# A change to a kernel

A Trainium2 kernel in Tile for eight cores. Each change is traced through the code before it is run; then its result is given, and at the end why.

## The inputs

From the reference program:

~~~python
D_MODEL = 1024
BATCH = 1
SEQ = 1024
DEPTH = 1
N_MIXERS = 4
GROUP_WIDTH = D_MODEL // N_MIXERS
N_HEADS = 4
HEAD_DIM = GROUP_WIDTH // N_HEADS
CHUNK = 64
CONV_WIDTH = 4
GLA_RANK = 16
GLA_TAU = 16.0
ROPE_BASE = 10000.0
N_GROUPS = 4
EXPERTS_PER_GROUP = 4
N_EXPERTS = N_GROUPS * EXPERTS_PER_GROUP
TOP_K = 2
D_EXPERT = D_MODEL // 2
ALPHA = (2 * DEPTH) ** 0.25
BETA = (8 * DEPTH) ** -0.25
LN_EPS = 1e-5
NORM_EPS = 1e-6
W = GROUP_WIDTH
IN_SPLITS = (W, W, W, W, W, W, W, W, N_HEADS, N_HEADS, W, W, W, W, GLA_RANK, W, W, W, W)
IN_DIM = 16 * W + 2 * N_HEADS + GLA_RANK
kernel_name = "hybrid_parallel_mixer_moe_block"
_first_inputs = setup_float32
_narrow_inputs = setup_float32
~~~

The reference program's inputs, by name, type and shape, before any split over the cores:

~~~text
x: bfloat16 [1, 1024, 1024]
c: bfloat16 [1, 1024]
ada_w: bfloat16 [1, 1024, 6144]
ada_b: bfloat16 [1, 6144]
w_in: bfloat16 [1, 1024, 4120]
mlstm_conv: bfloat16 [1, 4, 512]
mlstm_gate_b: bfloat16 [1, 8]
gla_w2: bfloat16 [1, 16, 256]
gla_b2: bfloat16 [1, 256]
hgrn_lb: bfloat16 [1, 256]
ret_norm: bfloat16 [1, 256]
mlstm_norm: bfloat16 [1, 256]
gla_norm: bfloat16 [1, 256]
hgrn_norm: bfloat16 [1, 256]
w_out: bfloat16 [1, 1024, 1024]
ln1_g: bfloat16 [1, 1024]
ln1_b: bfloat16 [1, 1024]
router_w: bfloat16 [1024, 16]
router_b: bfloat16 [16]
exp_w1: bfloat16 [1, 16, 1024, 512]
exp_w3: bfloat16 [1, 16, 1024, 512]
exp_w2: bfloat16 [1, 16, 512, 1024]
ln2_g: bfloat16 [1, 1024]
ln2_b: bfloat16 [1, 1024]
~~~

## The kernel

This version passes the check below. Parts that the changes do not touch are left out, as marked.

~~~python
import numpy as np
import ml_dtypes
import concourse.bass as bass
from concourse import mybir
from concourse.kernels.custom_comms.mesh import tile_mesh_allgather_device, tile_mesh_alltoall_device, tile_mesh_einops_device
BF = mybir.dt.bfloat16
F32 = mybir.dt.float32
U16 = mybir.dt.uint16
OP = mybir.AluOpType
AF = mybir.ActivationFunctionType
AX = mybir.AxisListType
G8 = [list(range(8))]
# ... lines 13 to 30 left out
def _tables():
# ... lines 32 to 37 left out
    t["maskb"] = np.tile(m, (1, 4))
# ... lines 39 to 65 left out
    cs = []
# ... lines 67 to 108 left out
    pk = {}
# ... lines 110 to 118 left out
def kernel(tc, ins, outs):
# ... lines 120 to 124 left out
    V, S, P, T = nc.vector, nc.scalar, nc.gpsimd, nc.tensor
    tb = {k: nc.inline_tensor(v, name="tb_" + k) for k, v in _tables().items()}
    def act(o, i, f, bias=None, scale=None):
        kw = {}
        if bias is not None:
            kw["bias"] = bias
        if scale is not None:
            kw["scale"] = scale
        return S.activation(o, i, f, **kw)
    def mm(o, l, r, start, stop, sk=False):
        return T.matmul(o, l, r, start=start, stop=stop, skip_group_check=sk)
    def after(a, b):
        tc.add_manual_dep(a.ins, b.ins.name, mybir.DependencyInfo(mybir.DependencyClass.NoSync, mybir.DependencyReason.DATA), reason="engine order")
    def tables(name, *prev):
        t = S.preload_act_table_set(name)
# ... lines 140 to 162 left out
    with top:
        cst = top.enter_context(tc.sbuf_pool(name="cst", bufs=1))
        ps = top.enter_context(tc.psum_pool(name="ps", bufs=1))
        def pst(name, shape=(128, 512), dt=F32, tag="ps", bufs=4):
            return ps.tile(list(shape), dt, name=name, tag=tag, bufs=bufs)
# ... lines 168 to 171 left out
        ident = cst.tile([128, 128], BF, name="ident")
        modc = cst.tile([128, 48], F32, name="modc")
        WO = cst.tile([128, 8, 1024], BF, name="WO", tag="WO", bufs=1)
# ... lines 175 to 179 left out
        yR = [cst.tile([128, 8, 64], BF, name="yR%d" % a) for a in range(2)]
        with tc.sbuf_pool(name="mx", bufs=1) as mx:
            c8 = load("c8", (8, 128), BF, ins["c"][0].rearrange("(k p) -> k p", k=8), pool=mx)
            nc.sync.dma_start(out=ident[:], in_=tb["ident"][:, :])
# ... lines 184 to 193 left out
            cwt = mx.tile([128, 4], BF, name="cwt")
# ... lines 195 to 200 left out
            gbt = mx.tile([96, 1], BF, name="gbt")
            nc.gpsimd.dma_start(out=gbt[32:33, :], in_=ins["mlstm_gate_b"][0:1, bass.ds(head, 1)])
            nc.gpsimd.dma_start(out=gbt[64:65, :], in_=ins["mlstm_gate_b"][0:1, bass.ds(head + 4, 1)])
            colb = mx.tile([128, 4], BF, name="colb")
            nc.gpsimd.dma_start(out=colb[0:64, 0:1], in_=ins["gla_b2"][:, :].rearrange("o p -> p o"))
            for m_ in range(2):
                nc.gpsimd.dma_start(out=cwt[64 * m_:64 * m_ + 64, :],
# ... lines 208 to 210 left out
            z8 = mx.tile([128, 32], F32, name="z8")
            V.memset(z8[:], 1.0)
            V.memset(z8[:].rearrange("p (c t) -> p c t", t=8)[:, :, 0:1], 0.0)
# ... lines 214 to 216 left out
            one1 = cst.tile([1, 128], BF, name="one1")
            V.memset(one1[:], 1.0)
            nones = cst.tile([1, 128], F32, name="nones")
            V.memset(nones[:], -1.0)
            onef = cst.tile([1, 1], F32, name="onef")
            V.memset(onef[:], 1.0)
            zrow = cst.tile([1, 512], BF, name="zrow")
            V.memset(zrow[:], 0.0)
# ... lines 225 to 228 left out
            ones64 = mx.tile([128, 64], BF, name="ones64")
            V.memset(ones64[:], 1.0)
# ... lines 231 to 234 left out
            mex = mx.tile([128, 8], F32, name="mex")
            V.memset(mex[:], 0.0)
            sx = mx.tile([128, 2, 72], BF, name="sx")
            V.memset(sx[:], 0.0)
            PBs = [mx.tile([128, 512], BF, name="PB%d" % q, tag="PB%d" % q, bufs=1) for q in range(2)]
            for q in range(2):
                P.memset(PBs[q][:], 0.0)
            V, S, T, P = ordered(V), ordered(S), ordered(T), ordered(P)
            th = mx.tile([8, 128], F32, name="th")
            act(th[:], c8[:], AF.Tanh, scale=0.5)
# ... lines 245 to 249 left out
            pc = pst("pc", (128, 8), BF, tag="pf", bufs=1)
            T.transpose(pc[:], cdb[:], ident[0:8, 0:8])
            condT = mx.tile([128, 8], BF, name="condT")
            V.tensor_copy(condT[:], pc[:])
            pm = pst("pm", (128, 6), F32, tag="acc", bufs=1)
# ... lines 255 to 257 left out
            mm(pm[:], adb[:], ident[0:6, 0:6], False, True, True)
            mod6 = mx.tile([128, 6], F32, name="mod6")
            V.tensor_copy(mod6[:], pm[:])
            tile_mesh_allgather_device(tc, modc[:].rearrange("p (r j) -> p r j", r=8), mod6[:], "R p f -> S p R f", replica_groups=G8)
            V.memset(wi[0:1, 0, 10:12, 0:1], 0.0)
            OFF = [0, 256, 1024, 1280, 512, 1536, 768, 1792, 2056, 3096, 2312, 3352, 2568, 3608, 2824, 3864]
            lnr = cst.tile([8, 4, 128], BF, name="lnr")
# ... lines 265 to 268 left out
            for sl in (10, 11, 8, 9, 4, 5, 12, 13, 0, 1, 2, 3, 6, 7, 14, 15):
                nc.sync.dma_start(out=wi[:, :, sl, :], in_=win[:, :, bass.ds(head * 64 + OFF[sl], 64)])
                if sl == 9:
                    nc.sync.dma_start(out=sel[:], in_=tb["sel"][:, :, :])
                if sl == 13:
                    nc.sync.dma_start(out=cb[:], in_=tb["cb"][:, :])
                    nc.sync.dma_start(out=rk[:], in_=tb["rk"][bass.ds(pid, 1)].rearrange("o p f -> p (o f)"))
            cs = rk[:].rearrange("p (a f) -> p a f", a=2)
            perm, blk, cenm, tri = (cb[:, 128 * i_:128 * i_ + 128] for i_ in range(4))
            alid = cb[:, 512:768].rearrange("p (a f) -> p a f", a=2)
            maskb = cb[:, 768:1280].bitcast(U16)
            cau = cb[:, 1280:1408]
# ... lines 281 to 286 left out
            for a, n in enumerate(("ln1_g", "ln1_b", "ln2_g", "ln2_b")):
                nc.sync.dma_start(out=lnr[:, a, :], in_=ins[n][0].rearrange("(k c) -> k c", k=8))
            wov = ins["w_out"][0].rearrange("(m h d) c -> m d h c", m=4, h=4)
            for m_ in range(4):
                nc.sync.dma_start(out=WO[:].rearrange("p (h a) c -> p h a c", a=2)[64 * (m_ % 2):64 * (m_ % 2) + 64, :, m_ // 2, :], in_=wov[m_])
# ... lines 292 to 303 left out
            def warm(n, src, cols=512, tag="oA"):
                pw = pst("pw", tag=tag, bufs=1)
                for _ in range(n):
                    mm(pw[:, 0:cols], ident[:], src, True, True)
            warm(8, ada[:, 0, 0:512])
            pt = [pst("pt%d" % q, (128, 2, 512), BF) for q in range(4)]
            for k in range(8):
                for n in range(4):
                    T.transpose(pt[k // 2][:, k % 2, 128 * n:128 * n + 128], xs[:, n, 128 * k:128 * k + 128], ident[:])
            pth = pst("pth", (128, 8, 4), BF, tag="pf", bufs=1)
            for k in range(8):
                T.transpose(pth[:, k, 0:3], xh[0:3, 128 * k:128 * k + 128], ident[0:3, 0:3])
            warm(4, ada[:, 0, 0:512])
            identf = cst.tile([128, 128], F32, name="identf")
            V.tensor_copy(identf[:], ident[:])
            cols = mx.tile([128, 4], F32, name="cols")
            V.tensor_copy(cols[0:64, 0:1], colb[0:64, 0:1])
            sc1p = mx.tile([128, 8], F32, name="sc1p")
            V.tensor_scalar(sc1p[:], modc[:, 8:16], 1.0, None, OP.add)
            hT = mx.tile([128, 8, 512], BF, name="hT")
            KO = [0, 4, 1, 2, 5, 3, 6, 7]
            for k in KO:
                src = pt[k // 2][:, k % 2, :]
                if k in (4, 5):
                    act(hT[:, k, :], src, AF.Identity, bias=modc[:, k:k + 1], scale=sc1p[:, k:k + 1])
                else:
                    V.tensor_scalar(hT[:, k, :], src, sc1p[:, k:k + 1], modc[:, k:k + 1], OP.mult, OP.add)
            hh = mx.tile([128, 8, 3], F32, name="hh")
            V.tensor_tensor(hh[:], pth[:, :, 0:3], sc1p[:].unsqueeze(2).to_broadcast([128, 8, 3]), OP.mult)
            V.tensor_tensor(hh[:], hh[:], modc[:, 0:8].unsqueeze(2).to_broadcast([128, 8, 3]), OP.add)
            hhb = mx.tile([128, 8, 3], BF, name="hhb")
            V.tensor_scalar(hhb[:], hh[:], per[:, 0:1], None, OP.mult)
            def proj(name, s0, **kw):
                p_ = pst(name, **kw)
                for i_, k in enumerate(KO):
# ... lines 339 to 365 stand in the diff
                pb = pst("pb", tag="pf", bufs=1)
                for q in range(4):
                    mm(pb[:, 128 * q:128 * q + 128], sel[:, 3 + 4 * hf + q, :], lnf[:, a_, :], True, True, True)
                return lambda: act(dst[:, 512 * hf:512 * hf + 512], pb[:], AF.Copy)
            pz = pst("pz", (64, 512))
            mm(pz[:], gw2[:], lrb[:], True, True)
            kB = mx.tile([128, 512], F32, name="kB")
            Z = mx.tile([128, 512], F32, name="Z", tag="tA")
            V.tensor_copy(Z[64:128, :], pKB[64:128, :])
            act(Z[0:64, :], pz[:], AF.Identity, bias=cols[0:64, 0:1])
            za = mx.tile([128, 512], F32, name="za", tag="tB")
            act(za[:], Z[:], AF.Abs)
            act(za[:], za[:], AF.Exp, scale=-1.0)
# ... lines 379 to 391 stand in the diff
                pv = pst("pv", (128, 2, 128))
                for i_, k in enumerate(KO):
                    mm(pv[:], hT[:, k, 128 * J:128 * J + 128], wi[:, k].rearrange("p (a s) f -> p a (s f)", a=2)[:, :, 256:384], i_ == 0, i_ == 7)
                pvs.append(pv)
# ... lines 396 to 414 stand in the diff
            G3 = Gc[:].rearrange("p (c t) -> p c t", t=16)
            E2 = mx.tile([128, 512], F32, name="E2", tag="tB")
            V.tensor_tensor(E2[:].rearrange("p (c t) -> p c t", t=16), G3[:, :, 15:16].to_broadcast([128, 32, 16]), G3, OP.subtract)
            ge = mx.tile([128, 32], F32, name="ge")
            V.tensor_copy(ge[:], G3[:, :, 15:16].rearrange("p c t -> p (c t)"))
            E1 = mx.tile([128, 512], F32, name="E1", tag="tA")
            V.tensor_tensor(E1[:].rearrange("p (c t) -> p c t", t=16), G3, G3[:, :, 7:8].to_broadcast([128, 32, 16]), OP.subtract)
            act(E2[:], E2[:], AF.Exp)
            ac = mx.tile([128, 32], F32, name="ac")
            act(ac[:], ge[:], AF.Exp)
# ... lines 425 to 448 stand in the diff
            def vb(J):
# ... lines 450 to 526 stand in the diff
            for k in range(4):
# ... lines 528 to 563 stand in the diff
            act(Mb[:], pMb[:], AF.Copy)
# ... lines 565 to 601 stand in the diff
                sl = slice(128 * J, 512)
                prs[J] = pst("pr")
                mm(prs[J][:, 0:n], KA[0:64, 128 * J:128 * J + 128], QA[0:64, sl], True, True)
                pms[J] = pst("pm_")
                mm(pms[J][:, 0:n], KA[64:128, 128 * J:128 * J + 128], QA[64:128, sl], True, True)
            def weightA(J):
                n = 512 - 128 * J
                ee = ees[J] = mx.tile([128, 512], F32, name="ag", bufs=2)
                V.scalar_tensor_tensor(ee[:, 0:128], Mb[:, 128 * J:128 * J + 128], acol[:, J:J + 1], cm, OP.add, OP.min)
# ... lines 611 to 684 stand in the diff
            dd = mx.tile([128, 512], F32, name="dd", tag="tmp", bufs=2)
            act(dd[64:128, :], dn[64:128, :], AF.Abs)
# ... lines 687 to 692 stand in the diff
            mm(pvb[:], blk[:], sqb[:], True, True)
            rsb = mx.tile([128, 512], F32, name="rsb", tag="tmp", bufs=2)
            act(rsb[:], pvb[:], AF.Ln, bias=epsn[:])
            act(rsb[:], rsb[:], AF.Exp, scale=-0.5)
            oAs = mx.tile([128, 512], BF, name="oAs", tag="Pr", bufs=2)
            V.tensor_copy(oAs[0:64, :], oA[0:64, :])
# ... lines 699 to 728 stand in the diff
            V, S, P, T = nc.vector, nc.scalar, nc.gpsimd, nc.tensor
        with tc.sbuf_pool(name="tk", bufs=1, reuse_waits="tile") as tk:
            rr = [pst("po0"), pst("po1")]
            for hf in range(2):
                hs_ = slice(512 * hf, 512 * hf + 512)
                for a_ in range(2):
                    mm(rr[hf][:], alid[:, a_, :], xres[:, hs_], a_ == 0, False)
            for hf, kk in [(hf, 2 * h_ + a_) for a_ in (1, 0) for hf in range(2) for h_ in range(4)]:
                    h_, a_ = kk // 2, kk % 2
                    lastw = mm(rr[hf][:], yR[a_][:, 2 * h_:2 * h_ + 2, :], WO[:, kk, 512 * hf:512 * hf + 512], False, kk == 6)
            ln1r = tk.tile([128, 2, 1024], BF, name="ln1r")
            for a, n in enumerate(("ln1_g", "ln1_b")):
                nc.sync.dma_start(out=ln1r[:, a, :], in_=ins[n][0].partition_broadcast(128))
            for a in range(2):
                after(act(ln1r[:, a, :], ln1r[:, a, :], AF.Copy, scale=ALPHA), lasty)
            plc = pst("plc", (128, 2, 8), BF, tag="pf", bufs=1)
            for a in range(2):
                T.transpose(plc[:, a, :], lnr[:, a, :], ident[0:8, 0:8])
            hA = cst.tile([128, 8], F32, name="hA")
            hC = cst.tile([128, 8], F32, name="hC")
            s2p = cst.tile([128, 8], F32, name="s2p")
            c_ = V.tensor_scalar(s2p[:], modc[:, 32:40], 1.0, None, OP.add)
            after(c_, lasty)
            V.tensor_tensor(hA[:], plc[:, 0, :], s2p[:], OP.mult)
            V.tensor_tensor(hC[:], plc[:, 1, :], s2p[:], OP.mult)
# ... lines 754 to 759 left out
            V.tensor_tensor(RWs[:], RWf[:], hA[:].unsqueeze(2).to_broadcast([128, 8, 16]), OP.mult)
            prb = pst("prb", (1, 16), tag="pf", bufs=1)
# ... lines 762 to 766 left out
            for hf in range(2):
                V.bn_stats(st[:, hf, :], rr[hf][:])
# ... lines 769 to 771 left out
            act(rs_[:], mv[:, 1:2], AF.Ln, bias=epsl[:])
            act(rs_[:], rs_[:], AF.Exp, scale=-0.5)
# ... lines 774 to 776 left out
            V.tensor_scalar(xn[:, 0:512], rr[0][:], mv[:, 0:1], rs_[:], OP.subtract, OP.mult)
            act(xn[:, 512:1024], rr[1][:], AF.Identity, bias=nmr[:], scale=rs_[:])
            hx = tk.tile([128, 8, 128], BF, name="hx")
            for q in range(2):
                px = pst("px", (128, 4, 128), BF)
                for k in range(4):
                    T.transpose(px[:, k, :], xn[:, 128 * (4 * q + k):128 * (4 * q + k) + 128], ident[:])
                o_ = hx[:, 4 * q:4 * q + 4, :]
                if q:
                    act(o_, px[:], AF.Copy)
# ... lines 787 to 790 left out
            tile_mesh_allgather_device(tc, xg[:, :], xn[:], "R p f -> S (R p) f", replica_groups=G8)
            P.tensor_tensor(x1[:], xn[:], ln1r[:, 0, :], OP.mult)
            P.tensor_tensor(x1[:], x1[:], ln1r[:, 1, :], OP.add)
# ... lines 794 to 802 left out
            sil_ = tables("silu_and_others", S.activation(pe[:], plg[:], AF.Exp, bias=mxl[:], accum_out=sm[:]))
# ... lines 804 to 816 left out
            V.tensor_tensor(t1[:].unsqueeze(2), hi[:, :, 0:1], hi[:, :, 1:2], OP.max)
            V.tensor_tensor(u1[:].unsqueeze(2), hi[:, :, 0:1], hi[:, :, 1:2], OP.min)
            V.tensor_tensor(u2[:].unsqueeze(2), lo[:, :, 0:1], lo[:, :, 1:2], OP.max)
# ... lines 820 to 829 left out
            V.tensor_tensor(ing[:], eq[:, 1:5], eq[:, 0:4], OP.subtract)
            wm = tk.tile([128, 4, 4], F32, name="wm")
            V.tensor_tensor(wm[:], sl_[:], u1[:].unsqueeze(2).to_broadcast([128, 4, 4]), OP.is_ge)
            V.tensor_tensor(wm[:], wm[:], ing[:].unsqueeze(2).to_broadcast([128, 4, 4]), OP.mult)
# ... lines 834 to 842 left out
            tile_mesh_allgather_device(tc, gall[:], gt[:], "R p f -> S p R f", replica_groups=G8, stream="ag")
# ... lines 844 to 847 left out
            for r in range(8):
                mm(pp[:, r + 1:9, :], onesb[:], fl[:, r:r + 1, :].to_broadcast([128, 8 - r, 4]), False, r == 7, True)
# ... lines 850 to 857 left out
            V.tensor_tensor(base[:], ends[:], ntf[:], OP.subtract)
            V.tensor_scalar(base[:], base[:], 128.0, None, OP.mult)
            pos3 = tk.tile([128, 8, 4], F32, name="pos3")
            V.tensor_tensor(pos3[:], pp[:, 0:8, :], base[:].unsqueeze(1).to_broadcast([128, 8, 4]), OP.add)
# ... lines 862 to 876 left out
            for nb in (2, 1):
                LT[nb] = cst.tile([128, 2, nb, 128], BF, name="LT%d" % nb)
                for c in range(nb):
                    pln = pst("pln", (128, 2, 128), tag="pf", bufs=1)
                    after(mm(pln[:], sel[:, si_, :], lnf[:, 2:4, :], True, True), lastw)
                    after(act(LT[nb][:, :, c, :], pln[:], AF.Copy), sil_)
                    si_ += 1
            tile_mesh_allgather_device(tc, x1g[:, :], x1[:], "R p f -> S (R p) f", replica_groups=G8)
            V, S, T, P = ordered(V), ordered(S), ordered(T), ordered(P)
# ... lines 886 to 891 left out
            pw = pst("pw", tag="oA", bufs=1)
            def slots(j0, j1, warm=0):
                n = j1 - j0
                OH = OHs[j0]
                pgt = pst("pgt", (128, 5, 24), tag="acc", bufs=1)
                for j in range(j0, j1):
                    for r in range(8):
                        mm(pgt[:, j - j0, :], OH[:, r, 128 * (j - j0):128 * (j - j0) + 128], gall[:, r, :], r == 0, r == 7, True)
                        if warm and j == j0:
                            mm(pw[:, 0:warm], ident[:], W2[:, 0, 0:warm], True, True)
                gs_ = tk.tile([128, 5, 24], F32, name="gs_", bufs=2)
                V.tensor_copy(gs_[:, 0:n, :], pgt[:, 0:n, :])
                V.tensor_tensor(oi[:, 0, j0:j1].unsqueeze(2), gs_[:, 0:n, 23:24], gs_[:, 0:n, 21:22], OP.add)
                for j in range(j0, j1):
                    P.indirect_dma_start(out=hg[:, j, :], out_offset=None, in_=xg[:, :],
# ... lines 907 to 912 left out
                V.tensor_tensor(oi[:, 1, j0:j1].unsqueeze(2), ot[:, 0:n, 0:1], ot[:, 0:n, 1:2], OP.add)
            xrs = {}
            own_ = tk.tile([128, 128], BF, name="own_")
            S.copy(own_[:].rearrange("p (q x) -> p q x", x=8), ident[:, bass.ds(pid * 16, 16)].unsqueeze(2).to_broadcast([128, 16, 8]))
            def own_rows(c0, c1):
                j0, j1 = BAT[c0][0], BAT[c1 - 1][1]
                nj, n = j1 - j0, c1 - c0
                po_ = pst("po_", (128, NT, 2), tag="acc", bufs=1)
# ... lines 921 to 924 left out
                V.tensor_tensor(ow5[:, 0:n, 0:nj], fc[:, 395:461].rearrange("p (b j) -> p b j", b=6)[:, c0:c1, j0:j1], ow[:, 0:nj].unsqueeze(1).to_broadcast([128, n, nj]), OP.mult)
# ... lines 926 to 999 left out
            def open_(b):
                cc.append(tail.enter_context(tc.collective(replica_groups=G8, sems=9, stream="tail", shared_outs=[by8(o_) for b_, o_ in oals.items() if b_] + [za[:]])))
            def send(sem, o_, i_, **kw):
                inc = cc[0].remote_dma_broadcast_einops(o_, i_, remote_sem=cc[0].sems[sem], **kw)
# ... lines 1004 to 1009 left out
                    tile_mesh_einops_device(tc, flat(zs[b][:]), by8(ysbs[b][:]), reduce="R (S p) f m -> S (p f) m", op=OP.add, sizes={"S": 8, "p": 16, "f": 8}, replica_groups=G8, stream=b)
                else:
                    send(b + 3, zs[b], by8(ysbs[b][:]), rearrange="R (S p) f m -> S (p f) R m", sizes={"S": 8, "p": 16, "f": 8})
            def norm2(b):
# ... lines 1014 to 1017 left out
                r2 = tk.tile([128, nb, 128], F32, name="r2", tag="r2%d" % nb, bufs=2)
# ... lines 1019 to 1075 left out
            def gather_(b):
                kw = dict(repeat="R (q f) m -> S (R q) f m", sizes={"q": 16, "f": 8})
# ... lines 1078 to 1143 left out
~~~

## The check

Each version is built for the chip and then run in the instruction-level simulator with its race detector on. The run must end, and the outputs must be finite and agree with the reference within bounds. A version can fail by a data race, a semaphore race, a deadlock, NaN or inf, wrong values, a read of memory that it has not written, or a refusal by the build. The simulator fills memory that was never written with NaN and refuses most reads of bytes that still belong to an earlier tile. Tile gives a tile its slot at its first write; tiles of one tag take their slots in the order in which the code first writes them, while other ready work may be reordered; a deadlock over slots is found when the kernel is built.

## Change 1, to the kernel above

~~~diff
--- before.py
+++ after.py
@@ -339,27 +339,27 @@
                     mm(p_[:], wi[:, k, s0:s0 + 2, :], hT[:, k, :], i_ == 0, i_ == 7)
                 return p_
             lnf = cst.tile([8, 6, 128], BF, name="lnf")
+            gb = mx.tile([96, 1], F32, name="gb")
+            V.tensor_copy(gb[32:33, :], gbt[32:33, :])
+            V.tensor_copy(gb[64:65, :], gbt[64:65, :])
+            cwf = mx.tile([128, 4], F32, name="cwf")
+            dgs = mx.tile([128, 4, 128], BF, name="dgs")
+            V.tensor_copy(cwf[:], cwt[:])
+            for k in range(4):
+                V.tensor_scalar(dgs[:, k, :], ident[:], cwf[:, k:k + 1], None, OP.mult)
             plr = pst("plr", (96, 512))
             for i_, k in enumerate(KO):
                 mm(plr[:], wl[:, k, :], hT[:, k, :], i_ == 0, i_ == 7)
+            lrb = mx.tile([16, 512], BF, name="lrb")
+            V.tensor_copy(lrb[:], plr[0:16, :])
+            irow = mx.tile([1, 512], F32, name="irow")
+            frow = mx.tile([1, 512], F32, name="frow")
+            act(frow[:], plr[64:65, :], AF.Identity, bias=gb[64:65, :])
+            act(irow[:], plr[32:33, :], AF.Identity, bias=gb[32:33, :])
+            pKB = proj("pKB", 10)
             pg2 = pst("pg2", (8, 2, 128), tag="pf", bufs=1)
             for a_ in range(2):
                 T.transpose(pg2[:, a_, :], modc[:, (40, 16)[a_]:(48, 24)[a_]], identf[:])
-            V.tensor_copy(lnf[:, 4:6, :], pg2[:])
-            gb = mx.tile([96, 1], F32, name="gb")
-            V.tensor_copy(gb[32:33, :], gbt[32:33, :])
-            V.tensor_copy(gb[64:65, :], gbt[64:65, :])
-            irow = mx.tile([1, 512], F32, name="irow")
-            frow = mx.tile([1, 512], F32, name="frow")
-            act(frow[:], plr[64:65, :], AF.Identity, bias=gb[64:65, :])
-            lrb = mx.tile([16, 512], BF, name="lrb")
-            V.tensor_copy(lrb[:], plr[0:16, :])
-            act(irow[:], plr[32:33, :], AF.Identity, bias=gb[32:33, :])
-            fa = mx.tile([1, 512], F32, name="fa")
-            act(fa[:], frow[:], AF.Abs)
-            act(fa[:], fa[:], AF.Exp, scale=-1.0)
-            act(fa[:], fa[:], AF.Ln, bias=onef[0:1, :])
-            pKB = proj("pKB", 10)
             g1r = cst.tile([128, 1024], BF, name="g1r")
             g2r = cst.tile([128, 1024], BF, name="g2r")
             def grow(dst, a_, hf):
@@ -379,13 +379,13 @@
             zl = za
             act(zl[:], za[:], AF.Ln, bias=1.0)
             V.tensor_copy(kB[0:64, :], pKB[0:64, :])
-            lfr = fa
-            V.scalar_tensor_tensor(lfr[:], frow[:], 0.0, fa[:], OP.min, OP.subtract)
-            Brow = frow
-            V.tensor_tensor_scan(Brow[:], one1[0:1, 0:1].to_broadcast([1, 512]), lfr[:], 0.0, OP.mult, OP.add)
+            V.tensor_copy(lnf[:, 4:6, :], pg2[:])
+            fa = mx.tile([1, 512], F32, name="fa")
+            act(fa[:], frow[:], AF.Abs)
+            act(fa[:], fa[:], AF.Exp, scale=-1.0)
+            act(fa[:], fa[:], AF.Ln, bias=onef[0:1, :])
             pQB = proj("pQB", 8)
-            g_ = grow(g1r, 5, 0)
-            g_()
+            grow(g1r, 5, 0)()
             Vt = mx.tile([128, 4, 4, 64], BF, name="Vt")
             pvs = []
             def values(J):
@@ -396,19 +396,14 @@
             def vcopy(J):
                 act(Vt[:, J, :, :].rearrange("p (a b) f -> p a (b f)", a=2), pvs[J][:], AF.Copy)
             values(0)
+            values(1)
             vcopy(0)
-            values(1)
-            vcopy(1)
-            g_ = grow(g1r, 5, 1)
-            tq = mx.tile([128, 512], F32, name="tq", tag="tmp", bufs=2)
-            act(tq[64:128, :], pQB[64:128, :], AF.Tanh, scale=0.5)
             lf = mx.tile([128, 512], F32, name="lf", tag="tC")
             V.scalar_tensor_tensor(lf[:], Z[:], 0.0, zl[:], OP.min, OP.subtract)
             ka = mx.tile([128, 512], F32, name="ka", tag="tmp", bufs=2)
             V.tensor_tensor(ka[64:128, :], lf[64:128, :], Z[64:128, :], OP.subtract)
             act(kB[64:128, :], ka[64:128, :], AF.Exp)
-            qB = mx.tile([128, 512], F32, name="qB")
-            act(qB[0:64, :], pQB[0:64, :], AF.Copy)
+            vcopy(1)
             V.tensor_scalar(lf[:], lf[:], per[:, 2:3], -10.0, OP.mult, OP.max)
             Gc = mx.tile([128, 512], F32, name="Gc")
             V.tensor_tensor_scan(Gc[:], rmask[:], lf[:], 0.0, OP.mult, OP.add)
@@ -425,24 +420,18 @@
             exqp = mx.tile([128, 512], F32, name="exqp", tag="tC")
             act(exqp[:], E1[:], AF.Exp, bias=per[:, 1:2])
             values(2)
-            vcopy(2)
             values(3)
-            g_()
-            vcopy(3)
-            arow = irow
-            V.tensor_tensor(arow[:], irow[:], Brow[:], OP.subtract)
-            az = mx.tile([128, 32], F32, name="az")
-            V.tensor_tensor(az[:], ac[:], z8[:], OP.mult)
             gcum = mx.tile([128, 32], F32, name="gcum")
             V.tensor_tensor_scan(gcum[:], rmask[:, 1:2].to_broadcast([128, 32]), ge[:], 0.0, OP.mult, OP.add)
             V.tensor_tensor(gcum[:], gcum[:], ge[:], OP.subtract)
+            az = mx.tile([128, 32], F32, name="az")
+            V.tensor_tensor(az[:], ac[:], z8[:], OP.mult)
             Kt = mx.tile([128, 512], BF, name="Kt")
             V.tensor_tensor(Kt[:], kB[:], E2[:], OP.mult)
-            M0 = mx.tile([1, 512], F32, name="M0", tag="M0")
-            V.tensor_tensor_scan(M0[:], arow[:], arow[:], -1e30, OP.max, OP.max)
-            V.scalar_tensor_tensor(mex[0:1, 0:1], M0[:, 511:512], 0.0, Brow[:, 511:512], OP.max, OP.add)
-            mrc = mx.tile([128, 8, 8], F32, name="mrc")
-            tile_mesh_allgather_device(tc, mrc[:], mex[:], "R p f -> S p R f", replica_groups=G8)
+            lfr = fa
+            V.scalar_tensor_tensor(lfr[:], frow[:], 0.0, fa[:], OP.min, OP.subtract)
+            Brow = frow
+            V.tensor_tensor_scan(Brow[:], one1[0:1, 0:1].to_broadcast([1, 512]), lfr[:], 0.0, OP.mult, OP.add)
             vbm = mx.tile([128, 8], BF, name="vbm")
             P.tensor_copy(vbm[:], maskb[:, 15:128:16])
             VB = mx.tile([128, 4, 2, 64, 8], BF, name="VB", tag="ada")
@@ -450,77 +439,81 @@
                 for q in range(2):
                     P.tensor_tensor(VB[:, J, q], Vt[:, J, 2 + q, :].unsqueeze(2).to_broadcast([128, 64, 8]),
                                     vbm[:].unsqueeze(1).to_broadcast([128, 64, 8]), OP.mult)
-            vb(0)
-            vb(1)
+            for J in range(4):
+                vb(J)
             pR = proj("pR", 0)
-            rb_ = mx.tile([128, 512], BF, name="rb_", tag="Pm", bufs=2)
-            act(rb_[:], pR[:], AF.Copy)
-            V.scalar_tensor_tensor(qB[64:128, :], tq[64:128, :], 1.0, pQB[64:128, :], OP.add, OP.mult)
-            Qp = mx.tile([128, 512], BF, name="Qp")
-            V.tensor_tensor(Qp[:], qB[:], exqp[:], OP.mult)
-            Sts, pus = [], []
-            def states(J):
-                pk = pst("pkB", (128, 128), BF)
-                T.transpose(pk[:], Kt[:, 128 * J:128 * J + 128], ident[:])
-                Kw = mx.tile([128, 128], BF, name="KwB", bufs=2)
-                act(Kw[:], pk[:], AF.Copy)
+            pkB = pst("pkB", (128, 4, 128), BF, tag="oA", bufs=1)
+            for J in range(4):
+                T.transpose(pkB[:, J, :], Kt[:, 128 * J:128 * J + 128], ident[:])
+            KwB = mx.tile([128, 4, 128], BF, name="KwB")
+            act(KwB[:], pkB[:], AF.Copy)
+            Sts, azbs, pus = [], [], []
+            def decays(J):
                 azb = mx.tile([128, 64, 8], F32, name="azb", tag="azb", bufs=2)
                 act(azb[:], az[:, 8 * J:8 * J + 8].unsqueeze(1).to_broadcast([128, 64, 8]), AF.Copy)
+                azbs.append(azb)
+            def states(J):
                 pu = pst("pu", (128, 64, 8))
                 for q in range(2):
-                    mm(pu[64 * q:64 * q + 64, :, :], Kw[:, 64 * q:64 * q + 64], VB[:, J, q], True, True, True)
-                pus.append((pu, azb))
+                    mm(pu[64 * q:64 * q + 64, :, :], KwB[:, J, 64 * q:64 * q + 64], VB[:, J, q], True, True, True)
+                pus.append(pu)
             def scan(J):
-                pu, azb = pus[J]
+                pu = pus[J]
                 St = mx.tile([128, 64, 8], BF, name="St", bufs=4)
                 if J:
                     V.scalar_tensor_tensor(pu[:, :, 0:1], Sts[-1][:, :, 7:8], ac[:, 8 * J:8 * J + 1], pu[:, :, 0:1], OP.mult, OP.add)
-                V.tensor_tensor_scan(St[:].rearrange("p v c -> p (v c)"), azb[:].rearrange("p v c -> p (v c)"), pu[:].rearrange("p v c -> p (v c)"), 0.0, OP.mult, OP.add)
+                V.tensor_tensor_scan(St[:].rearrange("p v c -> p (v c)"), azbs[J][:].rearrange("p v c -> p (v c)"), pu[:].rearrange("p v c -> p (v c)"), 0.0, OP.mult, OP.add)
                 Sts.append(St)
-            states(0)
+            decays(0)
             act(E1[:], E1[:], AF.Exp, scale=-1.0)
+            vcopy(2)
             act(Gc[:], Gc[:], AF.Exp, bias=per[:, 1:2])
             dcs = mx.tile([128, 32], F32, name="dcs")
             act(dcs[:], gcum[:], AF.Exp)
+            vcopy(3)
+            rb_ = mx.tile([128, 512], BF, name="rb_", tag="Pm", bufs=2)
+            act(rb_[:], pR[:], AF.Copy)
+            states(0)
             scan(0)
+            tq = mx.tile([128, 512], F32, name="tq", tag="tmp", bufs=2)
+            act(tq[64:128, :], pQB[64:128, :], AF.Tanh, scale=0.5)
+            decays(1)
+            qB = mx.tile([128, 512], F32, name="qB")
+            act(qB[0:64, :], pQB[0:64, :], AF.Copy)
+            pM = proj("pM", 2, tag="oB", bufs=1)
+            states(1)
+            arow = irow
+            V.tensor_tensor(arow[:], irow[:], Brow[:], OP.subtract)
+            M0 = mx.tile([1, 512], F32, name="M0", tag="M0")
+            V.tensor_tensor_scan(M0[:], arow[:], arow[:], -1e30, OP.max, OP.max)
+            V.scalar_tensor_tensor(mex[0:1, 0:1], M0[:, 511:512], 0.0, Brow[:, 511:512], OP.max, OP.add)
+            mrc = mx.tile([128, 8, 8], F32, name="mrc")
+            tile_mesh_allgather_device(tc, mrc[:], mex[:], "R p f -> S p R f", replica_groups=G8)
             Kp = mx.tile([128, 512], BF, name="Kp")
             V.tensor_tensor(Kp[:], kB[:], E1[:], OP.mult)
-            Qt = mx.tile([128, 512], BF, name="Qt")
-            P.tensor_tensor(Qt[:], qB[:], Gc[:], OP.mult)
-            vb(2)
-            prr = pst("prr", tag="pf", bufs=1)
+            prr = pst("prr")
             mm(prr[:], perm[:], rb_[:], True, True)
-            pM = proj("pM", 2, tag="acc", bufs=1)
             pMh = pst("pMh", (128, 3), tag="oA", bufs=1)
             for k in range(8):
                 mm(pMh[:], wi[:, k, 2:4, :], hhb[:, k, :], k == 0, k == 7)
             xe = mx.tile([128, 515], BF, name="xe")
             act(xe[:, 0:3], pMh[:], AF.Copy)
             act(xe[:, 3:515], pM[:], AF.Copy)
-            states(1)
-            r1 = mx.tile([128, 512], BF, name="r1", tag="Pr", bufs=2)
-            V.tensor_tensor(r1[:], rb_[:], cs[:, 0, :], OP.mult)
-            r2 = mx.tile([128, 512], BF, name="r2", tag="Pr", bufs=2)
-            V.tensor_tensor(r2[:], prr[:], cs[:, 1, :], OP.mult)
             scan(1)
-            cwf = mx.tile([128, 4], F32, name="cwf")
-            dgs = mx.tile([128, 4, 128], BF, name="dgs")
-            V.tensor_copy(cwf[:], cwt[:])
-            for k in range(4):
-                V.tensor_scalar(dgs[:, k, :], ident[:], cwf[:, k:k + 1], None, OP.mult)
-            QA = mx.tile([128, 512], BF, name="QA")
-            KA = mx.tile([128, 512], BF, name="KA")
-            V.tensor_tensor(QA[0:64, :], r1[0:64, :], r2[0:64, :], OP.add)
-            V.tensor_tensor(KA[0:64, :], r1[64:128, :], r2[64:128, :], OP.add)
-            mkv = maskb[:]
-            def inside(q, **kw):
-                pq = pst("pq", **kw)
-                for J in range(4):
-                    bl = slice(128 * J, 128 * J + 128)
-                    mm(pq[:, bl], Kp[64 * q:64 * q + 64, bl], Qp[64 * q:64 * q + 64, bl], True, True, True)
-                V.copy_predicated(PBs[q][:], mkv, pq[:])
-            inside(0, tag="oA", bufs=1)
-            pac = pst("pac", (128, 4))
+            V.scalar_tensor_tensor(qB[64:128, :], tq[64:128, :], 1.0, pQB[64:128, :], OP.add, OP.mult)
+            Qp = mx.tile([128, 512], BF, name="Qp")
+            V.tensor_tensor(Qp[:], qB[:], exqp[:], OP.mult)
+            Qt = mx.tile([128, 512], BF, name="Qt")
+            P.tensor_tensor(Qt[:], qB[:], Gc[:], OP.mult)
+            Qi = mx.tile([128, 512], BF, name="Qi")
+            P.tensor_tensor(Qi[:].rearrange("p (c t) -> p c t", t=16), Qt[:].rearrange("p (c t) -> p c t", t=16),
+                            dcs[:].unsqueeze(2).to_broadcast([128, 32, 16]), OP.mult)
+            for kk in range(8):
+                P.tensor_tensor(WO[:, kk, :], WO[:, kk, :], g1r[:], OP.mult)
+            states(2)
+            decays(2)
+            pGA = proj("pGA", 6, tag="pf", bufs=1)
+            pac = pst("pac", (128, 4), tag="oA", bufs=1)
             for J in range(4):
                 mm(pac[:, J:J + 1], arow[:, 128 * J:128 * J + 128], onef[:], True, True, True)
             pcv = pst("pcv", tag="acc", bufs=1)
@@ -528,36 +521,56 @@
                 mm(pcv[:], dgs[:, k, :], xe[:, k:k + 512], k == 0, k == 3)
             tcv = mx.tile([128, 512], F32, name="tcv", tag="tmp", bufs=2)
             act(tcv[:], pcv[:], AF.Tanh, scale=0.5)
-            states(2)
-            vb(3)
-            Qi = mx.tile([128, 512], BF, name="Qi")
-            P.tensor_tensor(Qi[:].rearrange("p (c t) -> p c t", t=16), Qt[:].rearrange("p (c t) -> p c t", t=16),
-                            dcs[:].unsqueeze(2).to_broadcast([128, 32, 16]), OP.mult)
+            states(3)
             scan(2)
-            V.scalar_tensor_tensor(QA[64:128, :], tcv[0:64, :], 1.0, pcv[0:64, :], OP.add, OP.mult)
+            decays(3)
+            tga = mx.tile([128, 512], F32, name="tga", tag="tga")
+            act(tga[:], pGA[:], AF.Tanh, scale=0.5)
+            gA = mx.tile([128, 512], BF, name="gA")
+            act(gA[0:64, :], pGA[0:64, :], AF.Copy)
+            r1 = mx.tile([128, 512], BF, name="r1", tag="Pr", bufs=2)
+            V.tensor_tensor(r1[:], rb_[:], cs[:, 0, :], OP.mult)
+            r2 = mx.tile([128, 512], BF, name="r2", tag="Pr", bufs=2)
+            V.tensor_tensor(r2[:], prr[:], cs[:, 1, :], OP.mult)
+            QA = mx.tile([128, 512], BF, name="QA")
+            KA = mx.tile([128, 512], BF, name="KA")
+            V.tensor_tensor(QA[0:64, :], r1[0:64, :], r2[0:64, :], OP.add)
+            V.tensor_tensor(KA[0:64, :], r1[64:128, :], r2[64:128, :], OP.add)
             V.scalar_tensor_tensor(KA[64:128, :], tcv[64:128, :], 1.0, pcv[64:128, :], OP.add, OP.mult)
-            pGA = proj("pGA", 6, tag="pf", bufs=1)
-            tga = mx.tile([128, 512], F32, name="tga", tag="tmp", bufs=2)
-            act(tga[:], pGA[:], AF.Tanh, scale=0.5)
-            inside(1, tag="oA", bufs=1)
-            oB = pst("oB", tag="oB", bufs=1)
-            mm(oB[:], one1[:], zrow[:], True, False, True)
-            states(3)
+            scan(3)
+            V.tensor_copy(sx[:, 1, 0:64], Sts[3][:, :, 7])
             acol = mx.tile([128, 4], F32, name="acol")
             V.tensor_copy(acol[:], pac[:])
             acl = mx.tile([128, 4], F32, name="acl")
             V.tensor_scalar(acl[:], acol[:], per[:, 3:4], None, OP.add)
-            scan(3)
-            V.tensor_copy(sx[:, 1, 0:64], Sts[3][:, :, 7])
             minr = mx.tile([1, 1], F32, name="minr")
             V.tensor_scalar(minr[:], mrc[0:1, bass.ds(head * 2, 1), 0:1].rearrange("p a b -> p (a b)"), per[0:1, 0:1], None, OP.mult)
             Mrow = M0
             V.tensor_scalar(Mrow[:], M0[:], minr[:], None, OP.max)
-            pGB = proj("pGB", 14, tag="acc", bufs=1)
-            tgb = mx.tile([128, 512], F32, name="tgb", tag="tmp", bufs=2)
+            pGB = proj("pGB", 14)
+            tgb = mx.tile([128, 512], F32, name="tgb", tag="tgb")
             act(tgb[:], pGB[:], AF.Tanh, scale=0.5)
-            gA = mx.tile([128, 512], BF, name="gA")
-            V.scalar_tensor_tensor(gA[0:64, :], tga[0:64, :], 1.0, pGA[0:64, :], OP.add, OP.mult)
+            gB = mx.tile([128, 512], BF, name="gB")
+            act(gB[0:64, :], pGB[0:64, :], AF.Copy)
+            oB = pst("oB", tag="oB", bufs=1)
+            mm(oB[:], one1[:], zrow[:], True, False, True)
+            def outSt(J):
+                for c in range(8):
+                    g = 8 * J + c + 1
+                    if g == 32:
+                        continue
+                    for q in range(2):
+                        mm(oB[64 * q:64 * q + 64, 16 * g:16 * g + 16], Sts[J][64 * q:64 * q + 64, :, c], Qt[64 * q:64 * q + 64, 16 * g:16 * g + 16], False, False, True)
+            def inside(q, **kw):
+                pq = pst("pq", **kw)
+                for J in range(4):
+                    bl = slice(128 * J, 128 * J + 128)
+                    mm(pq[:, bl], Kp[64 * q:64 * q + 64, bl], Qp[64 * q:64 * q + 64, bl], True, True, True)
+                return pq
+            pkA = pst("pkA", (128, 4, 128), BF)
+            for J in range(4):
+                T.transpose(pkA[:, J, :], KA[:, 128 * J:128 * J + 128], ident[:])
+            outSt(0)
             pMb = pst("pMb", tag="oA", bufs=1)
             mm(pMb[:], nones[:], Mrow[:], True, True)
             Mb = mx.tile([128, 512], F32, name="Mb")
@@ -565,37 +578,25 @@
             wjt = mx.tile([128, 4, 2], F32, name="wjt")
             V.tensor_copy(wjt[:, :, 0:1], per[:, 9:10].unsqueeze(1).to_broadcast([128, 4, 1]))
             act(wjt[:, :, 1:2], acol[:].unsqueeze(2), AF.Exp, bias=Mb[:, 511:512])
-            gB = mx.tile([128, 512], BF, name="gB")
-            V.scalar_tensor_tensor(gB[0:64, :], tgb[0:64, :], 1.0, pGB[0:64, :], OP.add, OP.mult)
+            V.scalar_tensor_tensor(QA[64:128, :], tcv[0:64, :], 1.0, pcv[0:64, :], OP.add, OP.mult)
+            mrow = fa
+            V.tensor_tensor(mrow[:], Mrow[:], Brow[:], OP.add)
+            outSt(1)
+            Kw = mx.tile([128, 4, 2, 64], BF, name="Kw")
+            V.tensor_tensor(Kw[:].rearrange("p j a f -> p (j a) f"), pkA[:].rearrange("p j (a f) -> p (j a) f", a=2),
+                            wjt[:].rearrange("p j a -> p (j a)").unsqueeze(2).to_broadcast([128, 8, 64]), OP.mult)
+            pq = [inside(0), inside(1, tag="oA", bufs=1)]
             pS = pst("pS", (128, 72), tag="pf", bufs=1)
             for J in range(4):
-                pk = pst("pk", (128, 128), BF)
-                T.transpose(pk[:], KA[:, 128 * J:128 * J + 128], ident[:])
-                Kw = mx.tile([128, 2, 64], BF, name="Kw", bufs=2)
-                V.tensor_tensor(Kw[:], pk[:].rearrange("p (a f) -> p a f", a=2), wjt[:, J, :].unsqueeze(2).to_broadcast([128, 2, 64]), OP.mult)
-                mm(pS[0:64, 0:64], Kw[:, 0, :], Vt[:, J, 0, :], J == 0, J == 3, True)
-                mm(pS[64:128, 0:64], Kw[:, 1, :], Vt[:, J, 1, :], J == 0, False, True)
-                mm(pS[64:128, 64:65], Kw[:, 1, :], ones64[:, 0:1], False, J == 3, True)
+                mm(pS[0:64, 0:64], Kw[:, J, 0, :], Vt[:, J, 0, :], J == 0, J == 3, True)
+                mm(pS[64:128, 0:64], Kw[:, J, 1, :], Vt[:, J, 1, :], J == 0, False, True)
+                mm(pS[64:128, 64:65], Kw[:, J, 1, :], ones64[:, 0:1], False, J == 3, True)
             V.tensor_copy(sx[0:64, 0, 0:64], pS[0:64, 0:64])
             V.tensor_copy(sx[64:128, 0, 0:65], pS[64:128, 0:65])
             srx = mx.tile([128, 8, 144], BF, name="srx")
             tile_mesh_allgather_device(tc, srx[:], sx[:].rearrange("p a f -> p (a f)"), "R p f -> S p R f", replica_groups=G8)
             V.memset(W13[0:1, 4, 0, 0, 0:1], 0.0)
             w13(4, 8)
-            def outsB(J):
-                bl = slice(128 * J, 128 * J + 128)
-                for q in range(2):
-                    mm(oB[64 * q:64 * q + 64, bl], Vt[:, J, 2 + q, :], PBs[q][:, bl], False, False, True)
-                for c in range(8):
-                    g = 8 * J + c
-                    if g == 0:
-                        continue
-                    St = Sts[(g - 1) // 8]
-                    for q in range(2):
-                        mm(oB[64 * q:64 * q + 64, 16 * g:16 * g + 16], St[64 * q:64 * q + 64, :, (g - 1) % 8], Qt[64 * q:64 * q + 64, 16 * g:16 * g + 16], False, False, True)
-            oA = pst("oA", tag="oA", bufs=1)
-            dn = pst("dn", tag="acc", bufs=1)
-            mrow = fa
             prs, pms, ees = {}, {}, {}
             def scoreA(J):
                 n = 512 - 128 * J
@@ -611,74 +612,82 @@
                 if J < 3:
                     act(ee[:, 128:n], Mb[:, 128 * J + 128:512], AF.Exp, bias=acl[:, J:J + 1])
                 act(ee[:, 0:128], ee[:, 0:128], AF.Exp, bias=per[:, 3:4])
+            Prs, Pms = {}, {}
+            def maskA(J):
+                n = 512 - 128 * J
+                Pr = Prs[J] = mx.tile([128, 512], BF, name="Pr", tag="Pr", bufs=2)
+                if J < 3:
+                    act(Pr[:, 128:n], prs[J][:, 128:n], AF.Copy)
+                V.tensor_tensor(Pr[:, 0:128], prs[J][:, 0:128], cau, OP.mult)
+                Pm = Pms[J] = mx.tile([128, 512], BF, name="Pm", tag="Pm", bufs=2)
+                V.tensor_tensor(Pm[:, 0:n], pms[J][:, 0:n], ees[J][:, 0:n], OP.mult)
             def outA(J):
                 n = 512 - 128 * J
                 sl = slice(128 * J, 512)
-                Pr = mx.tile([128, 512], BF, name="Pr", tag="Pr", bufs=2)
-                V.tensor_tensor(Pr[:, 0:128], prs[J][:, 0:128], cau, OP.mult)
-                if J < 3:
-                    act(Pr[:, 128:n], prs[J][:, 128:n], AF.Copy)
-                Pm = mx.tile([128, 512], BF, name="Pm", tag="Pm", bufs=2)
-                V.tensor_tensor(Pm[:, 0:n], pms[J][:, 0:n], ees[J][:, 0:n], OP.mult)
-                mm(oA[0:64, sl], Vt[:, J, 0, :], Pr[:, 0:n], J == 0, False, True)
-                mm(oA[64:128, sl], Vt[:, J, 1, :], Pm[:, 0:n], J == 0, False, True)
-                mm(dn[64:128, sl], ones64[:], Pm[:, 0:n], J == 0, False, True)
+                mm(oA[0:64, sl], Vt[:, J, 0, :], Prs[J][:, 0:n], J == 0, False, True)
+                mm(oA[64:128, sl], Vt[:, J, 1, :], Pms[J][:, 0:n], J == 0, False, True)
+                mm(dn[64:128, sl], ones64[:], Pms[J][:, 0:n], J == 0, False, True)
+            mkv = maskb[:]
+            scoreA(0)
             weightA(0)
-            scoreA(0)
-            V.tensor_tensor(mrow[:], Mrow[:], Brow[:], OP.add)
+            for q in range(2):
+                V.copy_predicated(PBs[q][:], mkv, pq[q][:])
+            weightA(1)
+            outSt(2)
+            pmb = pst("pmb", tag="pf", bufs=1)
+            mm(pmb[:], nones[:], mrow[:], True, True)
+            maskA(0)
             scoreA(1)
-            outsB(0)
-            weightA(1)
-            outA(0)
+            Fl = mx.tile([128, 512], F32, name="Fl", tag="tB")
+            act(Fl[64:128, :], pmb[64:128, :], AF.Exp)
+            outSt(3)
+            oA = pst("oA", tag="oA", bufs=1)
+            dn = pst("dn", tag="acc", bufs=1)
+            maskA(1)
+            weightA(2)
+            scoreA(2)
             pmi = pst("pmi", (128, 1), tag="pf", bufs=1)
             mm(pmi[:], nones[:], minr[:], True, True)
+            for J in range(4):
+                bl = slice(128 * J, 128 * J + 128)
+                for q in range(2):
+                    mm(oB[64 * q:64 * q + 64, bl], Vt[:, J, 2 + q, :], PBs[q][:, bl], False, False, True)
+            outA(0)
             minb = mx.tile([128, 1], F32, name="minb")
             V.scalar_tensor_tensor(minb[:], pmi[:], -1.0, per[:, 3:4], OP.mult, OP.add)
             Wq = mx.tile([128, 512], F32, name="Wq", tag="tA")
             act(Wq[64:128, :], Mb[64:128, :], AF.Exp, bias=minb[64:128, :])
-            scoreA(2)
-            outsB(1)
-            weightA(2)
+            weightA(3)
+            scoreA(3)
+            maskA(2)
             outA(1)
-            scoreA(3)
-            outsB(2)
-            pmb = pst("pmb", tag="pf", bufs=1)
-            mm(pmb[:], nones[:], mrow[:], True, True)
+            maskA(3)
+            outA(2)
             qAi = mx.tile([128, 512], BF, name="qAi")
             V.tensor_tensor(qAi[64:128, :], QA[64:128, :], Wq[64:128, :], OP.mult)
-            weightA(3)
-            outA(2)
-            outsB(3)
-            Fl = mx.tile([128, 512], F32, name="Fl", tag="tB")
-            act(Fl[64:128, :], pmb[64:128, :], AF.Exp)
             outA(3)
-            V.tensor_scalar(Fl[64:128, :], Fl[64:128, :], 2.0 ** -63, None, OP.max)
             for a, n in ((1, 0.5), (2, 0.5)):
                 V.tensor_scalar(cols[0:64, a:a + 1], colb[0:64, a:a + 1], n, None, OP.mult)
             V.tensor_copy(cols[64:128, 1:3], colb[64:128, 1:3])
             V.tensor_scalar(gB[64:128, :], tgb[64:128, :], 0.5, 0.5, OP.mult, OP.add)
-            V.tensor_scalar(gA[64:128, :], tga[64:128, :], 0.5, 0.5, OP.mult, OP.add)
             gBc = mx.tile([128, 512], BF, name="gBc")
             gAc = mx.tile([128, 512], BF, name="gAc")
-            V.tensor_scalar(gBc[0:64, :], gB[0:64, :], cols[0:64, 2:3], None, OP.mult)
-            V.tensor_scalar(gAc[0:64, :], gA[0:64, :], cols[0:64, 1:2], None, OP.mult)
             act(gBc[64:128, :], rmask[64:128, :], AF.Identity, bias=cols[64:128, 2:3], scale=0.0)
             act(gAc[64:128, :], rmask[64:128, :], AF.Identity, bias=cols[64:128, 1:2], scale=0.0)
             tables("natural_log_exp_and_others")
-            V.tensor_copy(lnf[:, 0:4, :], lnr[:])
-            for kk in range(8):
-                P.tensor_tensor(WO[:, kk, :], WO[:, kk, :], g1r[:], OP.mult)
             sin = mx.tile([128, 2, 72], BF, name="sin")
             V.tensor_scalar(sin[:].rearrange("p a f -> p (a f)"), srx[:, bass.ds(head * 2, 1), :].rearrange("p a f -> p (a f)"), per[:, 0:1], None, OP.mult)
             nrep = mx.tile([128, 64], BF, name="nrep")
             V.tensor_copy(nrep[64:128, :], sin[64:128, 0, 64:65].to_broadcast([64, 64]))
+            V.tensor_scalar(Fl[64:128, :], Fl[64:128, :], 2.0 ** -63, None, OP.max)
+            V.tensor_scalar(gA[64:128, :], tga[64:128, :], 0.5, 0.5, OP.mult, OP.add)
+            warm(6, hT[:, 0, :], tag="pf")
             for q in range(2):
                 qs = slice(64 * q, 64 * q + 64)
                 mm(oB[qs, :], sin[qs, 1, 0:64], Qi[qs, :], False, True, True)
+            mm(dn[64:128, :], nrep[64:128, :], qAi[64:128, :], False, True, True)
             mm(oA[0:64, :], sin[0:64, 0, 0:64], QA[0:64, :], False, True, True)
             mm(oA[64:128, :], sin[64:128, 0, 0:64], qAi[64:128, :], False, True, True)
-            mm(dn[64:128, :], nrep[64:128, :], qAi[64:128, :], False, True, True)
-            g_ = [grow(g2r, 4, 0)]
             oBs = mx.tile([128, 512], BF, name="oBs", tag="Pm", bufs=2)
             act(oBs[0:64, :], oB[0:64, :], AF.Copy)
             V.tensor_tensor(oBs[64:128, :], oB[64:128, :], gB[64:128, :], OP.mult)
@@ -687,6 +696,7 @@
             sqb = mx.tile([128, 512], BF, name="sqb", tag="Pm", bufs=2)
             act(sqb[:], oBs[:], AF.Square)
             V.scalar_tensor_tensor(dd[64:128, :], dd[64:128, :], 2.0 ** 63, Fl[64:128, :], OP.min, OP.max)
+            warm(4, hT[:, 0, :], tag="pf")
             act(dd[64:128, :], dd[64:128, :], AF.Ln)
             act(dd[64:128, :], dd[64:128, :], AF.Exp, scale=-1.0)
             pvb = pst("pvb")
@@ -699,30 +709,35 @@
             og = mx.tile([128, 512], F32, name="og", tag="tA")
             V.tensor_tensor(og[64:128, :], oA[64:128, :], gA[64:128, :], OP.mult)
             V.tensor_tensor(oAs[64:128, :], og[64:128, :], dd[64:128, :], OP.mult)
-            warm(6, hT[:, 0, :], tag="oA")
+            warm(4, hT[:, 0, :], tag="pf")
             pmn = pst("pmn")
             mm(pmn[:], cenm[:], oAs[:], True, True)
             sq = mx.tile([128, 512], BF, name="sq", tag="Pr", bufs=2)
             act(sq[:], pmn[:], AF.Square)
+            V.scalar_tensor_tensor(gBc[0:64, :], tgb[0:64, :], 1.0, gB[0:64, :], OP.add, OP.mult)
+            V.tensor_scalar(gBc[0:64, :], gBc[0:64, :], cols[0:64, 2:3], None, OP.mult)
             tB = mx.tile([128, 512], BF, name="tB", tag="PB1", bufs=1)
             V.tensor_tensor(tB[:], oBs[:], gBc[:], OP.mult)
             V.tensor_tensor(yT[1][:].rearrange("p s t -> p (s t)"), tB[:], rsb[:], OP.mult)
             tile_mesh_alltoall_device(tc, yR[1][:], yT[1][:], replica_groups=G8)
-            warm(2, hT[:, 0, :], tag="oA")
+            warm(2, hT[:, 0, :], tag="pf")
             pvr = pst("pvr")
             mm(pvr[:], blk[:], sq[:], True, True)
             rs = mx.tile([128, 512], F32, name="rs", tag="tmp", bufs=2)
             act(rs[:], pvr[:], AF.Ln, bias=epsn[:])
             act(rs[:], rs[:], AF.Exp, scale=-0.5)
+            V.scalar_tensor_tensor(gAc[0:64, :], tga[0:64, :], 1.0, gA[0:64, :], OP.add, OP.mult)
+            V.tensor_scalar(gAc[0:64, :], gAc[0:64, :], cols[0:64, 1:2], None, OP.mult)
             tA = mx.tile([128, 512], F32, name="tA", tag="tB")
             V.tensor_tensor(tA[:], pmn[:], gAc[:], OP.mult)
             lasty = V.tensor_tensor(yT[0][:].rearrange("p s t -> p (s t)"), tA[:], rs[:], OP.mult)
             tile_mesh_alltoall_device(tc, yR[0][:], yT[0][:], replica_groups=G8)
-            g_[0]()
-            grow(g2r, 4, 1)()
-            warm(8, hT[:, 0, :], tag="oA")
+            V.tensor_copy(lnf[:, 0:4, :], lnr[:])
+            for hf in range(2):
+                grow(g2r, 4, hf)()
+            warm(8, hT[:, 0, :], tag="pf")
             W2 = cst.tile([128, 8, 1024], BF, name="W2", tag="wiw2", bufs=1)
-            V.memset(W2[0:1, 0, 0:1], 0.0)
+            V.tensor_copy(W2[0:1, 0, 0:1], yR[0][0:1, 0, 0:1])
             nc.sync.dma_start(out=W2[:], in_=ins["exp_w2"][0].rearrange("(a b) f d -> (b f) a d", b=2))
             for q in range(4):
                 P.tensor_tensor(W2[:, 2 * q:2 * q + 2, 512:1024], W2[:, 2 * q:2 * q + 2, 512:1024], g2r[:, 512:1024].unsqueeze(1).to_broadcast([128, 2, 512]), OP.mult)
~~~

### Trace

1. The hunks in the diff's order.
 - Hunk 1: `gb`, `cwf` and `dgs` move ahead of `plr`. `lrb`, `frow`, `irow` follow it, then `pKB` (tag "ps"), then `pg2` (tag "pf"). The `lnf[:, 4:6, :]` copy and the `fa` chain leave.
 - Hunk 2: the `lnf` copy and `fa` return after `kB[0:64]`; `grow(g1r, 5, 0)()` is called at once; `lfr` and `Brow` leave.
 - Hunk 3: `values(1)` precedes `vcopy(0)`; `vcopy(1)` comes later; `tq` and the `qB` copy leave; the line `g_ = grow(g1r, 5, 1)` is removed.
 - Hunk 4: `vcopy(2)`, `vcopy(3)` and `g_()` are removed here; `az` moves; `lfr` and `Brow` arrive; the M0 gather leaves.
 - Hunk 5: four `vb`; one batched `pkB` (tag "oA"); `KwB`; `decays` split from `states`; `pM` on tag "oB"; `prr` on "ps"; the product of `WO` with `g1r` moves up; `pGA` on "pf".
 - Hunk 6: `states(3)`, own tags "tga" and "tgb", `outSt`, `inside` returning its tile, batched `pkA`.
 - Hunk 7: batched `Kw`; `outsB` disappears.
 - Hunk 8: `maskA` split from `outA`; the scores are reordered; gates and `lnf[:, 0:4]` move later; the `WO` product leaves the old place.
 - Hunks 9 and 10: warm matmuls on tag "pf"; both `grow(g2r, 4, hf)()` at the end; the gate products move; W2's first write becomes a copy from `yR[0]`.

2. Do the moved reads of hunk 1 find written bytes? `gbt` rows 32 and 64 and `cwt` come from DMAs issued long before. `plr` is read after its eight matmuls. `pg2` needs `identf`, which is copied before `cols`. `lnf[:, 4:6, :]` is written before `grow(g1r, 5, 0)`, which reads `lnf[:, 5, :]`. These close.

3. Do the four "ps" slots deadlock around the values? First writes on the tensor engine run: plr, pKB, pz, pQB, pv0, pv1, pv2, pv3, pR, pu0, pu1, prr, pu2, pu3, pGB, pkA, pq0, then the score pairs.
 - `pQB` is held until `V.scalar_tensor_tensor(qB[64:128, :], ...)`. With it, pv0, pv1 and pv2 fill four slots.
 - pv3 needs `vcopy(0)`, which has no later dependence. pR needs `vcopy(1)`, behind the Exp into `kB`, which needs only `lf` and `ka` from the vector engine.
 - pu0 needs `vcopy(2)`. On the scalar queue that stands behind the `KwB` copy, which waits for the `pkB` transposes. Those come before pu0 on the tensor queue, so there is no cycle.
 - pu1 takes pv3's slot after `vcopy(3)`; prr takes pR's after `rb_`. Then pQB, pu0, pu1 and prr are live, and pu2 needs `scan(0)`, which waits for nothing after pu0.
 - pu3 needs `scan(1)` or the `qB` write, both ahead of anything needing pu3. pGB takes the other of those two slots. pkA needs pu2 back, and `scan(2)` precedes the KA writes. No cycle appears.

4. Do the single banks turn over? "oA" goes pkB (freed by `KwB`), pMh (by `xe`), pac (by `acol`), pMb (by `Mb`), pq1 (by `copy_predicated`), then oA. "oB" goes pM (freed by `xe`), then oB. "acc" goes pm, pcv (freed by the `QA[64:128]` write), then dn. "pf" goes pg2, pb, pGA (freed by `tga` and `gA`), pS, pmb, pmi, pw. Each release precedes the next first write on its engines.

5. Do the score loops deadlock?
 - J=0: prs0 and pms0 join pq0. J=1: prs1 and pms1 need pq0 back; `copy_predicated` of q=0 stands before `maskA(0)`. J=2 needs `maskA(0)`, and J=3 needs `maskA(1)`; both precede them on the vector queue.
 - Tag "Pr" has two buffers: `maskA(2)` needs `outA(0)`, which the tensor queue issues before `scoreA(3)`. `maskA(3)` needs `outA(1)`, which is issued before `outA(2)`.
 - Tag "ag": `weightA(2)` needs `maskA(0)`, and `weightA(3)` needs `maskA(1)`. The "azb" pair likewise waits on `scan(0)` and `scan(1)`. These hold.

6. Are accumulation bits still in order in oB? The page on PSUM says that a first matmul clears bits over its bank and quadrants, and that later ones without the flag add where the bit is set. `mm(oB[:], one1[:], zrow[:], True, False, True)` still precedes every `outSt`, so reordering the addends is harmless. `outSt` uses g = 8J+c+1, from 1 to 31, skipping 32: the same column set as the removed loop.

7. Is each half of `g1r` written before the moved product reads it? The tile is `g1r = cst.tile([128, 1024], BF, name="g1r")`. A call to `grow` writes only `dst[:, 512 * hf:512 * hf + 512]`. The new code has `grow(g1r, 5, 0)()`, which writes columns 0 to 511. The call for columns 512 to 1023 was `g_ = grow(g1r, 5, 1)`, with its `g_()` in hunk 4, and both are on minus lines.

8. Does another line restore it? The plus lines hold only two other `grow` calls' worth of writes: `for hf in range(2): grow(g2r, 4, hf)()`, whose target is `g2r`. `g1r` is created inside hunk 1, and from there to the closing of pool "mx" every line is printed or stands in the diff; none writes `g1r` again. Lines left out lie before its creation or after the product.

9. What reads the missing half? `P.tensor_tensor(WO[:, kk, :], WO[:, kk, :], g1r[:], OP.mult)` takes all 1024 columns for kk from 0 to 7. For columns 512 to 1023 the second operand was never written. The simulator holds NaN there, so `WO[:, kk, 512:1024]` becomes NaN, then `rr[1]` through the `WO[:, kk, 512 * hf:...]` matmuls with hf=1, then the norm and every output. Nothing orders this away: it happens on every schedule and every core.

10. Remaining places. `gA[0:64]` and `gB[0:64]` are written by Copy before the late products read them with `tga` and `tgb`, which now keep their own tags. `W2[0:1, 0, 0:1]` copies from `yR[0]` after its alltoall, and the DMA overwrites it. Vector reads of `pkA` and `pq` take one PSUM input each. The Pool products touch SBUF only. The SBUF total cannot be formed from the printed lines, and the growth is a few KiB.

11. Weighing: slots and banks trace through without a cycle, and no race shows. The dropped second half of `g1r` is certain. The first event is the Pool read of never-written bytes; NaN in the outputs is its consequence. The forecast is a failure as a read of unwritten memory, with NaN as the neighbouring label.

Verdict before the run: it reads memory that it has not written, or goes out of bounds (chance of passing: 3 in 100).

### Result

The version read memory that it had not written, or went out of bounds.

~~~text
concourse.bass_interp.WorkerFailure: Worker process crashed during simulation: 1 (exit code 1), 2 (exit code 1), 3 (exit code 1), 4 (exit code 1), 5 (exit code 1), 6 (exit code 1), 7 (exit code 1), 8 (exit code 1)
Worker 1 raised RuntimeError: Attempt to read data for sbuf tensor Vt_463 (id: 74) accessed memory that's uninitialized
(The other workers' errors are in this exception's `raised`, and on stderr.)
~~~

## Trying a fix

Worker 1 reports a read of uninitialized memory in `Vt_463` (id: 74); processes 1 to 8 crashed, with the other workers' texts not shown. Tile takes dependences from program order. The new loop calls `vb(J)` for all four J, and each reads `Vt[:, J, 2 + q, :]`, but `vcopy(2)` and `vcopy(3)`, the writers of those blocks, now stand below it. So `vb(2)` and `vb(3)` wait for no writer. The change set this off by widening the loop while moving the copies down. A repair must put each product after its copy; moving only the two products keeps the new scalar order. The same slip hits `g1r`: steps 7 to 9 rightly found columns 512 to 1023 unwritten before the `WO` product, so its second `grow` must return.

~~~diff
--- before.py
+++ after.py
@@ -422,4 +422,5 @@
             values(2)
             values(3)
+            grow(g1r, 5, 1)()
             gcum = mx.tile([128, 32], F32, name="gcum")
             V.tensor_tensor_scan(gcum[:], rmask[:, 1:2].to_broadcast([128, 32]), ge[:], 0.0, OP.mult, OP.add)
@@ -440,5 +441,5 @@
                     P.tensor_tensor(VB[:, J, q], Vt[:, J, 2 + q, :].unsqueeze(2).to_broadcast([128, 64, 8]),
                                     vbm[:].unsqueeze(1).to_broadcast([128, 64, 8]), OP.mult)
-            for J in range(4):
+            for J in range(2):
                 vb(J)
             pR = proj("pR", 0)
@@ -468,8 +469,10 @@
             act(E1[:], E1[:], AF.Exp, scale=-1.0)
             vcopy(2)
+            vb(2)
             act(Gc[:], Gc[:], AF.Exp, bias=per[:, 1:2])
             dcs = mx.tile([128, 32], F32, name="dcs")
             act(dcs[:], gcum[:], AF.Exp)
             vcopy(3)
+            vb(3)
             rb_ = mx.tile([128, 512], BF, name="rb_", tag="Pm", bufs=2)
             act(rb_[:], pR[:], AF.Copy)
~~~

Every `vb` now follows its `vcopy`, and both halves of `g1r` precede the `WO` product. The second `pb` on tag "pf" needs only the first one's copy, earlier on the scalar queue, and `pGA` comes later. Pool waits for `vcopy(2)` and `vcopy(3)`, which wait for no Pool work. No tile is added. A further fault hidden by the early crash, in slots or in values, remains the main risk; a pass is more likely. Chance of passing: 80 in 100.

The patched version passed the check.

The pass confirms that both faults are gone; the patched version was not run on a chip. The patch cures them and keeps the change's late copies. Its second `grow` puts a scalar copy ahead of `KwB`. No run tested that line alone. Four corrections. "The same slip": the writer of the upper half of `g1r` was removed, not moved below its reader. "widening the loop": `vb(0)` and `vb(1)` were separate calls. "No tile is added": `grow` makes another `pb`. "no Pool work": it holds only for later Pool work, since `gbt`, behind the earlier `frow`, is loaded from Pool.

## Why change 1 failed

Tile takes dependencies from the access history in the order in which the code writes instructions. A write that stands below a read can only be ordered behind it. Before the change `vcopy(2)` and `vcopy(3)` stood before any `vb`, so every slice had its writer.

The second fault goes by the same history: a product over all 1024 columns of `g1r` needs a writer for each half, and before the change `grow(g1r, 5, 1)` and its `g_()` supplied the upper one, well above the `WO` product.

A chip would be harmed too (not run): `VB` would be built from stale SBUF bytes and enter the states through `states(2)` and `states(3)`.

The trace in hindsight. The outcome was forecast rightly, but the run stopped on another cause. Steps 7 to 9 decided it on `g1r` columns 512 to 1023; by the code that fault is real, and the patched version mends it too, but the run stopped on `Vt`.

Step 1 noted "four `vb`" and no later step asked who had written `Vt[:, 2]` and `Vt[:, 3]` by then. Step 3 used `vcopy(2)` and `vcopy(3)` as the releases of PSUM slots without comparing them with `vb`.

Step 11 is false in "The first event is the Pool read of never-written bytes", meant of `g1r`: the code puts `vb(2)` ahead of the `WO` product on Pool. The NaN that step 9 carries into every output, and that step 11 calls the consequence, did not come about: the simulator raised an error at the read of unwritten `Vt` bytes, and the run ended there without outputs. The slot and bank steps 3 to 5 fit the patched version, which built and ran without a deadlock.

To carry over. When a change delays or drops writes that fill a tile slice by slice, or merges their readers into one loop, match every reader's index with a writer earlier in program order, since Tile cannot make a read wait for a write that is written later.
